# Full hybrid block in raw Bass: stick-breaking attention, gMLP, PEER with a gathered row ring, and PLE, on five hand-synchronised engines

A Trainium2 kernel in raw Bass, reviewed for correctness before it was run.

## The reference

~~~python
import math
import jax, jax.numpy as jnp
from jax import lax
import numpy as np
D_MODEL = 1024
BATCH = 1
SEQ = 512
DEPTH = 1
ATTN_HEADS = 8
ATTN_HEAD_DIM = 64
ATTN_WIDTH = ATTN_HEADS * ATTN_HEAD_DIM
GMLP_GROUPS = 8
GMLP_GROUP_DIM = 64
GMLP_WIDTH = GMLP_GROUPS * GMLP_GROUP_DIM
MIX_WIDTH = ATTN_WIDTH + GMLP_WIDTH
IN_COLS = 3 * ATTN_WIDTH + 2 * GMLP_WIDTH
Q_BLOCK = 128
GMLP_CHUNK = 128
PEER_HEADS = 8
PEER_N_KEYS = 128
PEER_N_EXPERTS = PEER_N_KEYS * PEER_N_KEYS
PEER_QUERY_DIM = 256
PEER_HALF = PEER_QUERY_DIM // 2
PEER_TOPK = 16
PEER_TOKEN_BLOCK = 128
PLE_DIM = 256
LN_EPS = 1e-5
DEEPNORM_ALPHA = (2.0 * DEPTH) ** 0.25
DEEPNORM_BETA = (8.0 * DEPTH) ** -0.25
kernel_name = "hybrid_sb_attn_gmlp_peer_deepnorm"
def layer_norm(x, g, b):
    xf = x.astype(jnp.float32)
    mu = jnp.mean(xf, axis=-1, keepdims=True)
    var = jnp.mean(jnp.square(xf - mu), axis=-1, keepdims=True)
    y = (xf - mu) * lax.rsqrt(var + LN_EPS)
    return (y * g.astype(jnp.float32) + b.astype(jnp.float32)).astype(x.dtype)
def rms_norm(x, g):
    xf = x.astype(jnp.float32)
    y = xf * lax.rsqrt(jnp.mean(jnp.square(xf), axis=-1, keepdims=True) + LN_EPS)
    return (y * g.astype(jnp.float32)).astype(x.dtype)
def stick_breaking_attention(q, k, v):
    B, S, H, dh = q.shape
    nb = S // Q_BLOCK
    qh = q.transpose(0, 2, 1, 3)
    kh = k.transpose(0, 2, 1, 3)
    vh = v.transpose(0, 2, 1, 3)
    q_blocks = qh.reshape(B, H, nb, Q_BLOCK, dh).transpose(2, 0, 1, 3, 4)
    starts = jnp.arange(nb, dtype=jnp.int32) * Q_BLOCK
    scale = 1.0 / math.sqrt(dh)
    s_idx = jnp.arange(S, dtype=jnp.int32)
    def block(args):
        qb, start = args
        z = jnp.einsum('bhtd,bhsd->bhts', qb, kh).astype(jnp.float32) * scale
        t_idx = start + jnp.arange(Q_BLOCK, dtype=jnp.int32)
        mask = s_idx[None, :] < t_idx[:, None]
        log_beta = jax.nn.log_sigmoid(z)
        log_1m_beta = jnp.where(mask, jax.nn.log_sigmoid(-z), 0.0)
        suffix = lax.cumsum(log_1m_beta, axis=3, reverse=True) - log_1m_beta
        a = jnp.where(mask, jnp.exp(log_beta + suffix), 0.0)
        return jnp.einsum('bhts,bhsd->bhtd', a.astype(vh.dtype), vh)
    out = lax.map(block, (q_blocks, starts))
    return out.transpose(1, 0, 3, 2, 4).reshape(B, S, H * dh)
def gmlp_spatial_gating(u, v, vn_g, vn_b, w_s, b_s):
    B, S, _ = v.shape
    nc = S // GMLP_CHUNK
    v = layer_norm(v, vn_g, vn_b)
    vc = v.reshape(B, nc, GMLP_CHUNK, GMLP_GROUPS, GMLP_GROUP_DIM)
    causal = jnp.tril(jnp.ones((GMLP_CHUNK, GMLP_CHUNK), dtype=w_s.dtype))
    mixed = jnp.einsum('gts,bcsgd->bctgd', w_s * causal[None], vc)
    mixed = mixed + b_s.T[None, None, :, :, None]
    return u * mixed.reshape(B, S, GMLP_WIDTH)
def peer(x, w_q, sub_keys, u_tab, v_tab):
    B, S, D = x.shape
    q = (x @ w_q).reshape(B, S, PEER_HEADS, 2, PEER_HALF)
    scores = jnp.einsum('bshpk,hpnk->bshpn', q, sub_keys).astype(jnp.float32)
    s1, i1 = lax.top_k(scores[:, :, :, 0, :], PEER_TOPK)
    s2, i2 = lax.top_k(scores[:, :, :, 1, :], PEER_TOPK)
    cand = (s1[..., :, None] + s2[..., None, :]).reshape(B, S, PEER_HEADS, PEER_TOPK * PEER_TOPK)
    top_s, top_c = lax.top_k(cand, PEER_TOPK)
    ia = top_c // PEER_TOPK
    ib = top_c % PEER_TOPK
    ids = (jnp.take_along_axis(i1, ia, axis=-1) * PEER_N_KEYS
           + jnp.take_along_axis(i2, ib, axis=-1))
    gates = jax.nn.softmax(top_s, axis=-1).astype(x.dtype)
    T = B * S
    nblk = T // PEER_TOKEN_BLOCK
    xt = x.reshape(nblk, PEER_TOKEN_BLOCK, D)
    idt = ids.reshape(nblk, PEER_TOKEN_BLOCK, PEER_HEADS, PEER_TOPK)
    gt = gates.reshape(nblk, PEER_TOKEN_BLOCK, PEER_HEADS, PEER_TOPK)
    def block(args):
        xb, idb, gb = args
        ue = jnp.take(u_tab, idb, axis=0)
        h = jnp.einsum('thkd,td->thk', ue, xb)
        act = gb * jax.nn.gelu(h, approximate=False)
        ve = jnp.take(v_tab, idb, axis=0)
        return jnp.einsum('thk,thkd->td', act, ve)
    out = lax.map(block, (xt, idt, gt))
    return out.reshape(B, S, D)
def setup_inputs(seed: int = 0) -> dict:
    key = jax.random.key(seed)
    ks = jax.random.split(key, 24)
    f32 = jnp.float32
    n = lambda k, shape, s: jax.random.normal(k, shape, f32) * s
    L = DEPTH
    return {
        "x": n(ks[0], (BATCH, SEQ, D_MODEL), 1.0),
        "p": n(ks[1], (DEPTH, BATCH, SEQ, PLE_DIM), 1.0),
        "w_in": n(ks[2], (L, D_MODEL, IN_COLS), D_MODEL ** -0.5),
        "attn_out_g": 1.0 + n(ks[3], (L, ATTN_WIDTH), 0.05),
        "gmlp_vn_g": 1.0 + n(ks[4], (L, GMLP_WIDTH), 0.05),
        "gmlp_vn_b": n(ks[5], (L, GMLP_WIDTH), 0.02),
        "gmlp_ws": n(ks[6], (L, GMLP_GROUPS, GMLP_CHUNK, GMLP_CHUNK), GMLP_CHUNK ** -0.5),
        "gmlp_bs": 1.0 + n(ks[7], (L, GMLP_GROUPS, GMLP_CHUNK), 0.1),
        "gmlp_out_g": 1.0 + n(ks[8], (L, GMLP_WIDTH), 0.05),
        "w_out": n(ks[9], (L, MIX_WIDTH, D_MODEL), MIX_WIDTH ** -0.5 * DEEPNORM_BETA),
        "ln1_g": 1.0 + n(ks[10], (L, D_MODEL), 0.05),
        "ln1_b": n(ks[11], (L, D_MODEL), 0.02),
        "peer_wq": n(ks[12], (L, D_MODEL, PEER_HEADS * PEER_QUERY_DIM), D_MODEL ** -0.5),
        "peer_subkeys": n(ks[13], (L, PEER_HEADS, 2, PEER_N_KEYS, PEER_HALF), PEER_HALF ** -0.5),
        "peer_u": n(ks[14], (L, PEER_N_EXPERTS, D_MODEL), D_MODEL ** -0.5),
        "peer_v": n(ks[15], (L, PEER_N_EXPERTS, D_MODEL), DEEPNORM_BETA),
        "ln2_g": 1.0 + n(ks[16], (L, D_MODEL), 0.05),
        "ln2_b": n(ks[17], (L, D_MODEL), 0.02),
        "ple_wproj": n(ks[18], (L, PLE_DIM, D_MODEL), PLE_DIM ** -0.5 * DEEPNORM_BETA),
        "ple_wgate": n(ks[19], (L, D_MODEL, D_MODEL), D_MODEL ** -0.5),
        "ple_bgate": n(ks[20], (L, D_MODEL), 0.02),
        "ln3_g": 1.0 + n(ks[21], (L, D_MODEL), 0.05),
        "ln3_b": n(ks[22], (L, D_MODEL), 0.02),
    }
def reference(x, p, w_in, attn_out_g, gmlp_vn_g, gmlp_vn_b, gmlp_ws, gmlp_bs, gmlp_out_g, w_out,
              ln1_g, ln1_b, peer_wq, peer_subkeys, peer_u, peer_v, ln2_g, ln2_b,
              ple_wproj, ple_wgate, ple_bgate, ln3_g, ln3_b):
    B, S, D = x.shape
    for i in range(DEPTH):
        h = x @ w_in[i]
        q, k, v, gu, gv = jnp.split(
            h, [ATTN_WIDTH, 2 * ATTN_WIDTH, 3 * ATTN_WIDTH, 3 * ATTN_WIDTH + GMLP_WIDTH], axis=-1)
        hs = (B, S, ATTN_HEADS, ATTN_HEAD_DIM)
        attn = stick_breaking_attention(q.reshape(hs), k.reshape(hs), v.reshape(hs))
        attn = rms_norm(attn, attn_out_g[i])
        gm = gmlp_spatial_gating(jax.nn.gelu(gu, approximate=False), jax.nn.gelu(gv, approximate=False),
                                 gmlp_vn_g[i], gmlp_vn_b[i], gmlp_ws[i], gmlp_bs[i])
        gm = rms_norm(gm, gmlp_out_g[i])
        mix = jnp.concatenate([attn, gm], axis=-1) @ w_out[i]
        x = layer_norm(DEEPNORM_ALPHA * x + mix, ln1_g[i], ln1_b[i])
        ffn = peer(x, peer_wq[i], peer_subkeys[i], peer_u[i], peer_v[i])
        x = layer_norm(DEEPNORM_ALPHA * x + ffn, ln2_g[i], ln2_b[i])
        gate = jax.nn.sigmoid(x @ ple_wgate[i] + ple_bgate[i])
        ple = gate * (p[i] @ ple_wproj[i])
        x = layer_norm(DEEPNORM_ALPHA * x + ple, ln3_g[i], ln3_b[i])
    return x
_drawn_inputs = setup_inputs
def setup_inputs(seed=0):
    import zlib
    import numpy as np
    out = dict(_drawn_inputs(seed))
    spreads = {}
    factors = {'gmlp_vn_b': 3.793, 'ln2_b': 2.969, 'ple_bgate': 29.207, 'ln3_b': 2.835}
    for name, (base, spread) in spreads.items():
        noise = np.random.default_rng([zlib.crc32(name.encode()), seed]).standard_normal(out[name].shape)
        drawn = base * np.exp(spread * noise) if base else spread * noise
        out[name] = __import__('jax').numpy.asarray(drawn.astype(out[name].dtype))
    for name, factor in factors.items():
        out[name] = (out[name] * factor).astype(out[name].dtype)
    return out
~~~

## The kernel

A first version; none has passed the check yet.

The kernel runs the whole layer in fp32 with explicit semaphores. Attention keeps keys on partitions, so the suffix sums of the stick-breaking weights become triangular matmuls accumulated onto the scores in PSUM. PEER runs as 32 head-by-token-tile units. While one unit's expert rows stream through an eight-slot ring into diagonal matmuls, the next unit's query, top-k and gates are prepared. One SBUF arena is laid out twice, for mixing and then for PEER and PLE, and the last head overlaps PLE and the final norms with the remaining units.

~~~python
import math
from contextlib import ExitStack
import numpy as np
import concourse.bass as bass
from concourse import mybir
FP32 = mybir.dt.float32
U32 = mybir.dt.uint32
I32 = mybir.dt.int32
ALU = mybir.AluOpType
ACT = mybir.ActivationFunctionType
AX = mybir.AxisListType
P = 128
D = 1024
S = 512
NT = S // P
KD = D // P
AH, DH = 8, 64
AW = AH * DH
G = 8
WB = AW // P
PH, TOPK, NKEY = 8, 16, 128
QD = 256
PLE = 256
EPS = 1e-5
ALPHA = 2.0 ** 0.25
QSCALE = 1.0 / math.sqrt(DH)
NEG = -3.0e38
RING = 8
GRP = 4
NG = TOPK // GRP
RANK_STEPS = 18
HEAD_STEPS = NT * (RANK_STEPS + 1)
DIAGS = 4
HALF = D // 2
ZOFF = {0: 0, 1: 512, 3: 896, 2: 1024}
ZCOLS = 1280
def zlen(s):
    return S - P * s
class Counter:
    def __init__(self, sem):
        self.sem, self.n, self.base = sem, 0, 0
    def inc(self, instruction, by=1):
        instruction.then_inc(self.sem, by)
        self.n += by
def hold(eng, sem, value, passed):
    eng.wait_ge(sem, value)
    eng.sem_inc(passed, 1)
def build(nc, a, out):
    ctx = ExitStack()
    with ctx:
        def sb(name, shape, dt=FP32):
            return ctx.enter_context(nc.sbuf_tensor(name, shape, dt))
        def sem(name):
            return ctx.enter_context(nc.semaphore(name))
        x1 = sb("x1", [P, NT, D])
        x1T = sb("x1T", [P, KD, S])
        wq_head = sb("wq_head", [P, KD, QD])
        subk = sb("subk", [P, PH * 2 * NKEY])
        ident = sb("ident", [P, P])
        neg_tri = sb("neg_tri", [P, P])
        neg_one = sb("neg_one", [P, P])
        ones = sb("ones", [P, 1])
        iota16 = sb("iota16", [P, TOPK])
        gA = sb("gA", [P, WB])
        gG = sb("gG", [P, WB])
        stats = sb("stats", [P, 4, 6])
        aggr = sb("aggr", [P, 4, 2])
        var_e = sb("var_e", [P, 8])
        std = sb("std", [P, 8])
        rinv = sb("rinv", [P, 8])
        rtmp = sb("rtmp", [P, 8])
        rstd = sb("rstd", [P, 8])
        rsn = sb("rsn", [P, 2 * NT])
        arena = sb("arena", [P, 36864])
        at = [0]
        def take(n):
            at[0] += n
            return arena[:, at[0] - n:at[0]]
        ring_w = take(8192)
        wgrp = [ring_w[:, 0:4096], ring_w[:, 4096:8192]]
        w_out = ring_w.rearrange("p (c n) -> p c n", c=8)
        ln1_g, ln1_b = take(D), take(D)
        xT_flat = take(4096)
        xT = xT_flat.rearrange("p (k s) -> p k s", k=KD)
        squares = xT_flat.rearrange("p (c s) -> p c s", c=8)
        qk_flat = take(4096)
        qT = qk_flat[:, 0:2048].rearrange("p (b s) -> p b s", b=WB)
        kT = qk_flat[:, 2048:4096].rearrange("p (b s) -> p b s", b=WB)
        x_nat = qk_flat.rearrange("p (t d) -> p t d", t=NT)
        guT = take(2048).rearrange("p (b s) -> p b s", b=WB)
        v_tok = take(2048).rearrange("p (t c) -> p t c", t=NT)
        gv = take(2048).rearrange("p (t c) -> p t c", t=NT)
        attnT = take(2048).rearrange("p (b s) -> p b s", b=WB)
        gmT = take(2048).rearrange("p (b s) -> p b s", b=WB)
        wsT = take(1024).rearrange("p (g t) -> p g t", g=G)
        vn_g, vn_b = take(AW), take(AW)
        bs_b = take(AW).rearrange("p (b t) -> p b t", b=WB)
        e_buf = take(2 * ZCOLS).rearrange("p (i n) -> p i n", i=2)
        l_buf = take(2 * ZCOLS).rearrange("p (i n) -> p i n", i=2)
        at[0] = 0
        rows = take(RING * 2 * D).rearrange("p (r n) -> p r n", r=RING)
        acc = take(NT * D).rearrange("p (t d) -> p t d", t=NT)
        w_gate = take(KD * D).rearrange("p (k n) -> p k n", k=KD)
        w_proj = take(2 * D).rearrange("p (k n) -> p k n", k=2)
        ln2_g, ln2_b, ln3_g, ln3_b, b_gate = (take(D) for _ in range(5))
        pT = take(2 * S).rearrange("p (k s) -> p k s", k=2)
        assert at[0] <= 36864
        qs = sb("qs", [P, QD])
        left = sb("left", [P, 2, NKEY])
        top = sb("top", [P, 2, TOPK])
        topi = sb("topi", [P, 2, TOPK], U32)
        topf = sb("topf", [P, 2, TOPK])
        cand = sb("cand", [P, TOPK * TOPK])
        cleft = sb("cleft", [P, TOPK * TOPK])
        best = sb("best", [P, 2, TOPK])
        besti = sb("besti", [P, TOPK], U32)
        nib = sb("nib", [P, 2, TOPK], U32)
        nibf = sb("nibf", [P, 2, TOPK])
        hot = sb("hot", [P, 2, TOPK, TOPK])
        pick = sb("pick", [P, 2, TOPK])
        ids = sb("ids", [P, 2, TOPK], I32)
        negmax = sb("negmax", [P, 2])
        expv = sb("expv", [P, 2, TOPK])
        esum = sb("esum", [P, 2])
        erec = sb("erec", [P, 2])
        gates = sb("gates", [P, 2, TOPK])
        hid = sb("hid", [P, 2, TOPK])
        gel = sb("gel", [P, 2, TOPK])
        actv = sb("actv", [P, 2, TOPK])
        diag = sb("diag", [P, DIAGS, P])
        ps = ctx.enter_context(nc.psum_tensor("ps", [P, 8, 512], FP32))
        psf = ps[:, :, :].rearrange("p b n -> p (b n)")
        xT_in = sem("xT_in")
        w_in = [sem(f"w_in{i}") for i in range(8)]
        small_in = sem("small_in")
        wout_in = [sem("wout_in0"), sem("wout_in1")]
        x_in = sem("x_in")
        ln1_in = sem("ln1_in")
        subk_in = sem("subk_in")
        wq_in = sem("wq_in")
        tail_in = sem("tail_in")
        const_ready = sem("const_ready")
        ws_masked = sem("ws_masked")
        proj_done = sem("proj_done")
        act_evac = sem("act_evac")
        dve_evac = sem("dve_evac")
        z_done = sem("z_done")
        log_ready = sem("log_ready")
        l_ready = sem("l_ready")
        l_masked = sem("l_masked")
        arg_done = sem("arg_done")
        a_ready = sem("a_ready")
        a_masked = sem("a_masked")
        av_done = sem("av_done")
        attn_sq = sem("attn_sq")
        attn_scaled = sem("attn_scaled")
        gvn_ready = sem("gvn_ready")
        mixed_done = sem("mixed_done")
        gm_ready = sem("gm_ready")
        gm_out = sem("gm_out")
        ssq_done = sem("ssq_done")
        rms_ready = sem("rms_ready")
        wout_done = sem("wout_done")
        pa_scaled = sem("pa_scaled")
        x1_ready = sem("x1_ready")
        x1_tr = sem("x1_tr")
        x1T_ready = sem("x1T_ready")
        var_ready = sem("var_ready")
        std_ready = sem("std_ready")
        dve_at = sem("dve_at")
        act_at = sem("act_at")
        q_done = sem("q_done")
        qs_ready = sem("qs_ready")
        score_done = sem("score_done")
        score_used = sem("score_used")
        ids_ready = sem("ids_ready")
        exp_ready = sem("exp_ready")
        gates_ready = sem("gates_ready")
        rows_in = [sem(f"rows_in{i}") for i in range(RING)]
        dots_done = sem("dots_done")
        gel_ready = sem("gel_ready")
        actv_ready = sem("actv_ready")
        diag_ready = sem("diag_ready")
        slot_free = sem("slot_free")
        sum_free = sem("sum_free")
        x2_ready = sem("x2_ready")
        x2_tr = sem("x2_tr")
        x2T_ready = sem("x2T_ready")
        ple_done = sem("ple_done")
        gate_in = sem("gate_in")
        gate_ready = sem("gate_ready")
        ple_used = sem("ple_used")
        out_ready = sem("out_ready")
        out_done = sem("out_done")
        dve_passed = sem("dve_passed")
        pool_passed = sem("pool_passed")
        block = ctx.enter_context(nc.Block())
        @block.sync
        def _(sp):
            sp.dma_start(xT, a["xT"][:, :, :]).then_inc(xT_in, 16)
            for b in range(WB):
                sp.dma_start(wgrp[0][:, b * D:(b + 1) * D],
                             a["w_q"][:, b * D:(b + 1) * D]).then_inc(w_in[b], 16)
            sp.dma_start(wgrp[1], a["w_k"][:, :]).then_inc(w_in[4], 16)
            sp.dma_start(wsT, a["wsT"][:, :, :]).then_inc(small_in, 16)
            sp.dma_start(vn_g, a["gmlp_vn_g"][0, :].partition_broadcast(P)).then_inc(small_in, 16)
            sp.dma_start(vn_b, a["gmlp_vn_b"][0, :].partition_broadcast(P)).then_inc(small_in, 16)
            for half in range(2):
                sp.dma_start(bs_b[half * DH:(half + 1) * DH, :, :],
                             a["gmlp_bs"][0].rearrange("(b h) t -> h b t", h=2)[half]
                             .partition_broadcast(DH)).then_inc(small_in, 16)
            sp.dma_start(gA[:, :], a["gA"][:, :]).then_inc(small_in, 16)
            sp.dma_start(gG[:, :], a["gG"][:, :]).then_inc(small_in, 16)
            sp.dma_start(subk[:, :], a["subk"][:, :]).then_inc(subk_in, 16)
            sp.dma_start(wq_head[:, :, :], a["wq"][0]).then_inc(wq_in, 16)
            sp.wait_ge(proj_done, 4)
            sp.dma_start(wgrp[0], a["w_gv"][:, :]).then_inc(w_in[5], 16)
            sp.wait_ge(proj_done, 8)
            sp.dma_start(wgrp[1], a["w_gu"][:, :]).then_inc(w_in[6], 16)
            sp.wait_ge(proj_done, 12)
            sp.dma_start(wgrp[0], a["w_v"][:, :]).then_inc(w_in[7], 16)
            sp.dma_start(ln1_g, a["ln1_g"][0, :].partition_broadcast(P)).then_inc(ln1_in, 16)
            sp.dma_start(ln1_b, a["ln1_b"][0, :].partition_broadcast(P)).then_inc(ln1_in, 16)
            sp.wait_ge(proj_done, 16)
            sp.dma_start(w_out[:, 4:8, :], a["w_out"][:, 4:8, :]).then_inc(wout_in[1], 16)
            sp.wait_ge(proj_done, 20)
            sp.dma_start(w_out[:, 0:4, :], a["w_out"][:, 0:4, :]).then_inc(wout_in[0], 16)
            sp.wait_ge(arg_done, AH)
            sp.dma_start(x_nat, a["x"][:, :, :]).then_inc(x_in, 16)
            sp.wait_ge(x1T_ready, NT)
            for dst, src in ((w_gate, a["w_gate"][:, :, :]), (w_proj, a["w_proj"][:, :, :]), (pT, a["pT"][:, :, :])):
                sp.dma_start(dst, src).then_inc(tail_in, 16)
            for dst, name in ((ln2_g, "ln2_g"), (ln2_b, "ln2_b"), (ln3_g, "ln3_g"), (ln3_b, "ln3_b"),
                              (b_gate, "ple_bgate")):
                sp.dma_start(dst, a[name][0, :].partition_broadcast(P)).then_inc(tail_in, 16)
            with sp.Fori(0, PH - 1) as h:
                sp.wait_ge(q_done, h * NT + NT)
                sp.dma_start(wq_head[:, :, :], a["wq"][bass.ds(h + 1, 1)].rearrange("h p k n -> (h p) k n"))\
                  .then_inc(wq_in, 16)
            for t in range(NT):
                sp.wait_ge(out_ready, t + 1)
                sp.dma_start(out[0, t * P:(t + 1) * P, :], acc[:, t, :]).then_inc(out_done, 16)
            sp.wait_ge(out_done, 16 * NT)
        @block.gpsimd
        def _(pool):
            nc.gpsimd.memset(ident[:, :], 0.0).then_inc(const_ready, 1)
            nc.gpsimd.memset(neg_tri[:, :], -1.0).then_inc(const_ready, 1)
            nc.gpsimd.memset(neg_one[:, :], -1.0).then_inc(const_ready, 1)
            nc.gpsimd.memset(ones[:, :], 1.0).then_inc(const_ready, 1)
            nc.gpsimd.iota(iota16[:, :], pattern=[[1, TOPK]], base=0, channel_multiplier=0,
                           allow_small_or_imprecise_dtypes=True).then_inc(const_ready, 1)
            pool.wait_ge(const_ready, 5)
            nc.gpsimd.affine_select(out=ident[:, :], in_=ident[:, :], compare_op=ALU.not_equal, fill=1.0,
                                    base=0, pattern=[[-1, P]], channel_multiplier=1).then_inc(const_ready, 1)
            nc.gpsimd.affine_select(out=neg_tri[:, :], in_=neg_tri[:, :], compare_op=ALU.is_ge, fill=0.0,
                                    base=0, pattern=[[-1, P]], channel_multiplier=1).then_inc(const_ready, 1)
            pool.wait_ge(small_in, 16 * 7)
            nc.gpsimd.affine_select(out=wsT, in_=wsT, compare_op=ALU.is_ge, fill=0.0, base=0,
                                    pattern=[[0, G], [1, P]], channel_multiplier=-1).then_inc(ws_masked, 1)
            def keep_past(buf, s, done, last):
                blk = buf[:, ZOFF[s]:ZOFF[s] + P]
                i = nc.gpsimd.affine_select(out=blk, in_=blk, compare_op=ALU.is_gt, fill=0.0, base=0,
                                            pattern=[[1, P]], channel_multiplier=-1)
                i.then_inc(done, 1)
            for h in range(AH + 1):
                if h < AH:
                    pool.wait_ge(l_ready, h + 1)
                    for s in range(NT):
                        keep_past(l_buf[:, h % 2, :], s, l_masked, s == NT - 1)
                if h >= 1:
                    pool.wait_ge(a_ready, h)
                    for s in range(NT):
                        keep_past(e_buf[:, (h - 1) % 2, :], s, a_masked, s == NT - 1)
            def gather_unit(u, t):
                pool.wait_ge(ids_ready, u + 1)
                for c in range(TOPK):
                    hold(pool, slot_free, u * TOPK + c + 1, pool_passed)
                    nc.gpsimd.indirect_dma_start(
                        out=rows[:, c % RING, :], out_offset=None, in_=a["uv"][:, :],
                        in_offset=bass.IndirectOffsetOnAxis(ap=ids[:, t % 2, c:c + 1], axis=0),
                    ).then_inc(rows_in[c % RING], 16)
            with pool.Fori(0, PH) as h:
                for t in range(NT):
                    gather_unit(h * NT + t, t)
        @block.tensor
        def _(pe):
            mm = nc.tensor.matmul
            def project_T(blk, w, j):
                for k in range(KD):
                    i = mm(ps[:, blk % 8, :], w[:, j * D + k * P:j * D + (k + 1) * P], xT[:, k, :],
                           start=(k == 0), stop=(k == KD - 1))
                i.then_inc(proj_done, 1)
            def project_tok(blk, w, t):
                for k in range(KD):
                    i = mm(ps[:, blk % 8, :], xT[:, k, t * P:(t + 1) * P], w[:, k * AW:(k + 1) * AW],
                           start=(k == 0), stop=(k == KD - 1))
                i.then_inc(proj_done, 1)
            pe.wait_ge(xT_in, 16)
            for b in range(WB):
                pe.wait_ge(w_in[b], 16)
                project_T(b, wgrp[0], b)
            pe.wait_ge(w_in[4], 16)
            for b in range(WB):
                project_T(4 + b, wgrp[1], b)
            pe.wait_ge(w_in[5], 16)
            for t in range(NT):
                pe.wait_ge(act_evac, t + 1)
                project_tok(8 + t, wgrp[0], t)
            pe.wait_ge(w_in[6], 16)
            for b in range(WB):
                pe.wait_ge(dve_evac, b + 1)
                project_T(12 + b, wgrp[1], b)
            pe.wait_ge(w_in[7], 16)
            for t in range(NT):
                pe.wait_ge(act_evac, 4 + t + 1)
                project_tok(16 + t, wgrp[0], t)
            def z_cols(h, s, n0=0):
                base = (h % 2) * 3 * 512 + ZOFF[s]
                return psf[:, base + n0:base + zlen(s)]
            def scores(h, s, start):
                r = slice(DH * (h % 2), DH * (h % 2) + DH)
                return mm(z_cols(h, s), kT[r, h // 2, s * P:(s + 1) * P], qT[r, h // 2, s * P:S],
                          start=start, stop=False, skip_group_check=True)
            def open_scores(h):
                if h >= 2:
                    pe.wait_ge(a_ready, h - 1)
                for s in (0, 1, 3, 2):
                    i = scores(h, s, s != 3)
                i.then_inc(z_done, 1)
            pe.wait_ge(act_evac, 12)
            pe.wait_ge(dve_evac, 8)
            pe.wait_ge(const_ready, 7)
            open_scores(0)
            for h in range(AH):
                if h + 1 < AH:
                    open_scores(h + 1)
                pe.wait_ge(l_masked, NT * (h + 1))
                for s in (0, 1, 3, 2):
                    for j in range(s, NT):
                        n0 = (j - s) * P
                        i = mm(z_cols(h, s, n0), (neg_tri if j == s else neg_one)[:, :],
                               l_buf[:, h % 2, ZOFF[j]:ZOFF[j] + zlen(j)], start=False,
                               stop=(j == NT - 1), skip_group_check=True)
                i.then_inc(arg_done, 1)
                pe.wait_ge(a_masked, NT * (h + 1))
                if h >= 4 and h % 2 == 0:
                    pe.wait_ge(attn_sq, h // 2 - 1)
                    pe.wait_ge(attn_scaled, h // 2 - 1)
                r = slice(DH * (h % 2), DH * (h % 2) + DH)
                for s in range(NT):
                    i = mm(ps[r, 6 + (h // 2) % 2, s * P:S], v_tok[:, s, h * DH:(h + 1) * DH],
                           e_buf[:, h % 2, ZOFF[s]:ZOFF[s] + zlen(s)], start=(s == 0), stop=(s == NT - 1),
                           skip_group_check=True)
                i.then_inc(av_done, 1)
            pe.wait_ge(ws_masked, 1)
            pe.wait_ge(gvn_ready, 1)
            for b in range(WB):
                for g in (2 * b, 2 * b + 1):
                    r = slice(DH * (g % 2), DH * (g % 2) + DH)
                    for t in range(NT):
                        i = mm(ps[r, b, t * P:(t + 1) * P], gv[:, t, g * DH:(g + 1) * DH], wsT[:, g, :],
                               start=(t == 0), stop=True, skip_group_check=True)
                i.then_inc(mixed_done, 1)
            pe.wait_ge(attn_sq, WB)
            for kind in range(2):
                if kind == 1:
                    pe.wait_ge(gm_out, WB)
                for t in range(NT):
                    for c in range(WB):
                        i = mm(ps[:, 4, kind * NT + t:kind * NT + t + 1],
                               squares[:, kind * WB + c, t * P:(t + 1) * P], ones[:, :],
                               start=(c == 0), stop=(c == WB - 1))
            i.then_inc(ssq_done, 1)
            def project_out(t):
                for kind, src in ((0, attnT), (1, gmT)):
                    for j in range(2):
                        for c in range(WB):
                            i = mm(ps[:, (t % 2) * 4 + 2 * kind + j, :], src[:, c, t * P:(t + 1) * P],
                                   w_out[:, kind * WB + c, j * HALF:(j + 1) * HALF],
                                   start=(c == 0), stop=(c == WB - 1))
                i.then_inc(wout_done, 1)
            def transpose_x1(t):
                pe.wait_ge(x1_ready, t + 1)
                for k in range(KD):
                    i = nc.tensor.transpose(ps[:, (t % 2) * 4 + k // 4, (k % 4) * P:(k % 4 + 1) * P],
                                            x1[:, t, k * P:(k + 1) * P], ident[:, :])
                i.then_inc(x1_tr, 1)
            pe.wait_ge(wout_in[0], 16)
            pe.wait_ge(wout_in[1], 16)
            pe.wait_ge(attn_scaled, WB)
            project_out(0)
            pe.wait_ge(rms_ready, 1)
            for t in range(1, NT):
                if t >= 2:
                    pe.wait_ge(x1T_ready, t - 1)
                project_out(t)
                transpose_x1(t - 1)
            transpose_x1(NT - 1)
            def query(h, t, u):
                if t == 0:
                    pe.wait_ge(wq_in, h * 16 + 16)
                pe.wait_ge(qs_ready, u)
                for half in range(2):
                    for k in range(KD):
                        i = mm(ps[:, 4, half * P:(half + 1) * P], wq_head[:, k, half * P:(half + 1) * P],
                               x1T[:, k, t * P:(t + 1) * P], start=(k == 0), stop=(k == KD - 1))
                i.then_inc(q_done, 1)
            def key_scores(h, t, u):
                pe.wait_ge(qs_ready, u + 1)
                pe.wait_ge(score_used, u)
                for half in range(2):
                    i = mm(ps[:, 5, half * P:(half + 1) * P], qs[:, half * P:(half + 1) * P],
                           subk[:, bass.ds((h * 2 + half) * NKEY, NKEY)], start=True, stop=True)
                i.then_inc(score_done, 1)
            def combine(u, t, c):
                if c == 0:
                    pe.wait_ge(sum_free, u + 1)
                pe.wait_ge(diag_ready, u * TOPK + c + 1)
                for j in range(2):
                    i = mm(ps[:, 2 * (t % 2) + j, :], diag[:, c % DIAGS, :],
                           rows[:, c % RING, D + j * HALF:D + (j + 1) * HALF],
                           start=(c == 0), stop=(c == TOPK - 1))
                i.then_inc(slot_free, 1)
            def x2_transposes(t):
                pe.wait_ge(x2_ready, t + 1)
                if t:
                    pe.wait_ge(ple_used, 2 * t)
                for k in range(KD):
                    i = nc.tensor.transpose(ps[:, 6 + k // 4, (k % 4) * P:(k % 4 + 1) * P],
                                            acc[:, t, k * P:(k + 1) * P], ident[:, :])
                i.then_inc(x2_tr, 1)
            def ple_products(t, j):
                if t == 0 and j == 0:
                    pe.wait_ge(tail_in, 16 * 8)
                if j == 0:
                    pe.wait_ge(x2T_ready, t + 1)
                else:
                    pe.wait_ge(ple_used, 2 * t + 1)
                for k in range(KD):
                    mm(ps[:, 6, :], x1T[:, k, t * P:(t + 1) * P], w_gate[:, k, j * HALF:(j + 1) * HALF],
                       start=(k == 0), stop=(k == KD - 1))
                for k in range(2):
                    i = mm(ps[:, 7, :], pT[:, k, t * P:(t + 1) * P], w_proj[:, k, j * HALF:(j + 1) * HALF],
                           start=(k == 0), stop=(k == 1))
                i.then_inc(ple_done, 1)
            pe.wait_ge(subk_in, 16)
            pe.wait_ge(x1T_ready, NT)
            query(0, 0, 0)
            key_scores(0, 0, 0)
            def unit(h, t, last_head):
                u = h * NT + t
                nxt = (h, t + 1, u + 1) if t + 1 < NT else (h + 1, 0, u + 1)
                more = not (last_head and t == NT - 1)
                if more:
                    query(*nxt)
                for c in range(TOPK):
                    combine(u, t, c)
                    if c == 1 and more:
                        key_scores(*nxt)
                    if last_head and t:
                        if c == 7:
                            x2_transposes(t - 1)
                        if c == 11:
                            ple_products(t - 1, 0)
                        if c == 15:
                            ple_products(t - 1, 1)
            nc.tensor.matmul(ps[:, 7, 0:1], ident[:, :], ones[:, :], start=True, stop=True)\
              .then_inc(slot_free, RING)
            with pe.Fori(0, PH - 1) as h:
                for t in range(NT):
                    unit(h, t, False)
            for t in range(NT):
                unit(PH - 1, t, True)
            x2_transposes(NT - 1)
            ple_products(NT - 1, 0)
            ple_products(NT - 1, 1)
        @block.scalar
        def _(act):
            fn = nc.scalar.activation
            for b in range(WB):
                act.wait_ge(proj_done, b + 1)
                fn(qT[:, b, :], ps[:, b, :], ACT.Copy, scale=QSCALE).then_inc(act_evac, 1)
            for t in range(NT):
                act.wait_ge(proj_done, 8 + t + 1)
                fn(gv[:, t, :], ps[:, t, :], ACT.Gelu).then_inc(act_evac, 1)
            for b in range(WB):
                act.wait_ge(proj_done, 12 + b + 1)
                fn(guT[:, b, :], ps[:, 4 + b, :], ACT.Gelu).then_inc(act_evac, 1)
            stds = Counter(std_ready)
            def sqrt_var(n):
                act.wait_ge(var_ready, stds.n + 1)
                stds.inc(fn(std[:, 0:n], var_e[:, 0:n], ACT.Sqrt))
            sqrt_var(NT)
            for h in range(AH + 1):
                if h < AH:
                    e = e_buf[:, h % 2, :]
                    act.wait_ge(z_done, h + 1)
                    if h >= 2:
                        act.wait_ge(av_done, h - 1)
                    z = psf[:, (h % 2) * 1536:(h % 2) * 1536 + ZCOLS]
                    fn(e, z, ACT.Abs).then_inc(act_at, 1)
                    act.wait_ge(act_at, 2 * h + 1)
                    fn(e, e, ACT.Exp, scale=-1.0).then_inc(act_at, 1)
                    act.wait_ge(act_at, 2 * h + 2)
                    fn(e, e, ACT.Ln, bias=1.0).then_inc(log_ready, 1)
                if h >= 1:
                    g = h - 1
                    act.wait_ge(arg_done, g + 1)
                    fn(e_buf[:, g % 2, :], psf[:, (g % 2) * 1536:(g % 2) * 1536 + ZCOLS], ACT.Exp)\
                        .then_inc(a_ready, 1)
                    if g % 2 == 0 and g >= 2:
                        b = g // 2 - 1
                        act.wait_ge(av_done, g)
                        fn(squares[:, b, :], ps[:, 6 + b % 2, :], ACT.Square).then_inc(attn_sq, 1)
            act.wait_ge(av_done, AH)
            fn(squares[:, WB - 1, :], ps[:, 6 + (WB - 1) % 2, :], ACT.Square).then_inc(attn_sq, 1)
            for b in range(WB):
                act.wait_ge(gm_ready, b + 1)
                fn(squares[:, WB + b, :], guT[:, b, :], ACT.Square)
                fn(gmT[:, b, :], guT[:, b, :], ACT.Copy, scale=gG[:, b:b + 1]).then_inc(gm_out, 1)
            sqrt_var(2 * NT)
            def scaled_attn(t):
                act.wait_ge(wout_done, t + 1)
                act.wait_ge(rms_ready, 1)
                fn(x1[:, t, :], psf[:, (t % 2) * 2048:(t % 2) * 2048 + D], ACT.Copy,
                   scale=rsn[:, t:t + 1]).then_inc(pa_scaled, 1)
            def keep_x1T(t):
                act.wait_ge(x1_tr, t + 1)
                fn(x1T[:, :, t * P:(t + 1) * P],
                   psf[:, (t % 2) * 2048:(t % 2) * 2048 + D].rearrange("p (k n) -> p k n", k=KD),
                   ACT.Copy).then_inc(x1T_ready, 1)
            scaled_attn(0)
            for t in range(NT):
                sqrt_var(1)
                if t + 1 < NT:
                    if t + 1 < 2:
                        scaled_attn(t + 1)
                keep_x1T(t)
                if 2 <= t + 2 < NT:
                    scaled_attn(t + 2)
            def keep_query(u):
                act.wait_ge(q_done, u + 1)
                act.wait_ge(score_done, u)
                fn(qs[:, :], ps[:, 4, 0:QD], ACT.Copy).then_inc(qs_ready, 1)
            def gate_exp(u, t):
                act.wait_ge(ids_ready, u + 1)
                fn(expv[:, t % 2, :], best[:, t % 2, :], ACT.Exp, bias=negmax[:, t % 2:t % 2 + 1],
                   accum_out=esum[:, t % 2:t % 2 + 1]).then_inc(exp_ready, 1)
            def activate(u, t, g):
                i = t % 2
                cols = slice(g * GRP, (g + 1) * GRP)
                act.wait_ge(dots_done, u * TOPK + (g + 1) * GRP)
                if g == 0:
                    act.wait_ge(gates_ready, u + 1)
                fn(gel[:, i, cols], hid[:, i, cols], ACT.Gelu).then_inc(gel_ready, 1)
                act.wait_ge(gel_ready, u * NG + g + 1)
                for c in range(g * GRP, (g + 1) * GRP):
                    fn(actv[:, i, c:c + 1], gel[:, i, c:c + 1], ACT.Copy, scale=gates[:, i, c:c + 1])\
                        .then_inc(actv_ready, 1)
                for c in range(g * GRP, (g + 1) * GRP):
                    act.wait_ge(actv_ready, u * TOPK + c + 1)
                    act.wait_ge(slot_free, u * TOPK + c + 1 + RING - DIAGS)
                    fn(diag[:, c % DIAGS, :], ident[:, :], ACT.Copy, scale=actv[:, i, c:c + 1])\
                        .then_inc(diag_ready, 1)
            def keep_x2T(t):
                act.wait_ge(x2_tr, t + 1)
                fn(x1T[:, :, t * P:(t + 1) * P], psf[:, 3072:4096].rearrange("p (k n) -> p k n", k=KD),
                   ACT.Copy).then_inc(x2T_ready, 1)
            def gate_sigmoid(t, j):
                act.wait_ge(gate_in, 2 * t + j + 1)
                half = x1[:, t, j * HALF:(j + 1) * HALF]
                fn(half, half, ACT.Sigmoid).then_inc(gate_ready, 1)
            keep_query(0)
            gate_exp(0, 0)
            def unit(h, t, last_head):
                u = h * NT + t
                more = not (last_head and t == NT - 1)
                if more:
                    keep_query(u + 1)
                activate(u, t, 0)
                if more:
                    gate_exp(u + 1, t + 1)
                if last_head and t:
                    sqrt_var(1)
                activate(u, t, 1)
                activate(u, t, 2)
                if last_head and t:
                    keep_x2T(t - 1)
                activate(u, t, 3)
                if last_head and t:
                    gate_sigmoid(t - 1, 0)
                    gate_sigmoid(t - 1, 1)
                    sqrt_var(1)
            with act.Fori(0, PH - 1) as h:
                for t in range(NT):
                    unit(h, t, False)
            for t in range(NT):
                unit(PH - 1, t, True)
            sqrt_var(1)
            keep_x2T(NT - 1)
            gate_sigmoid(NT - 1, 0)
            gate_sigmoid(NT - 1, 1)
            sqrt_var(1)
        @block.vector
        def _(dve):
            v = nc.vector
            seen = Counter(dve_at)
            def step(ins):
                seen.inc(ins)
                dve.wait_ge(dve_at, seen.base + seen.n)
            def step_to_max(ins):
                seen.inc(ins)
                hold(dve, dve_at, seen.base + seen.n, dve_passed)
            asked = Counter(var_ready)
            def rsqrt(n, out_):
                dve.wait_ge(std_ready, asked.n)
                step(v.reciprocal(rinv[:, 0:n], std[:, 0:n]))
                step(v.tensor_tensor(rtmp[:, 0:n], rinv[:, 0:n], rinv[:, 0:n], ALU.mult))
                step(v.scalar_tensor_tensor(out=rtmp[:, 0:n], in0=rtmp[:, 0:n], scalar=-0.5, in1=var_e[:, 0:n],
                                            op0=ALU.mult, op1=ALU.mult))
                step(v.scalar_tensor_tensor(out=out_, in0=rtmp[:, 0:n], scalar=1.5, in1=rinv[:, 0:n],
                                            op0=ALU.add, op1=ALU.mult))
            def layer_norm_stats(src):
                for j in range(2):
                    step(v.bn_stats(stats[:, j, :], src[:, j * HALF:(j + 1) * HALF]))
                step(v.bn_aggr(aggr[:, 0, :], stats[:, 0:2, :]))
                asked.inc(v.tensor_scalar_add(var_e[:, 0:1], aggr[:, 0, 1:2], EPS))
            def layer_norm_apply(src, g, b, done):
                rsqrt(1, rstd[:, 0:1])
                step(v.tensor_scalar(src, src, aggr[:, 0, 0:1], rstd[:, 0:1], ALU.subtract, ALU.mult))
                step(v.tensor_tensor(src, src, g, ALU.mult))
                v.tensor_tensor(src, src, b, ALU.add).then_inc(done, 1)
            for b in range(WB):
                dve.wait_ge(proj_done, 4 + b + 1)
                v.tensor_copy(kT[:, b, :], ps[:, 4 + b, :]).then_inc(dve_evac, 1)
            for t in range(NT):
                dve.wait_ge(act_evac, 4 + t + 1)
                step(v.bn_stats(stats[:, t, :], gv[:, t, :]))
                step(v.bn_aggr(aggr[:, t, :], stats[:, t, :]))
            asked.inc(v.tensor_scalar_add(var_e[:, 0:NT], aggr[:, :, 1], EPS))
            for t in range(NT):
                dve.wait_ge(proj_done, 16 + t + 1)
                v.tensor_copy(v_tok[:, t, :], ps[:, t, :]).then_inc(dve_evac, 1)
            rsqrt(NT, rstd[:, 0:NT])
            dve.wait_ge(small_in, 16 * 7)
            def gv_norm(t):
                step(v.tensor_scalar(gv[:, t, :], gv[:, t, :], aggr[:, t, 0:1], rstd[:, t:t + 1],
                                     ALU.subtract, ALU.mult))
                step(v.tensor_tensor(gv[:, t, :], gv[:, t, :], vn_g, ALU.mult))
                i = v.tensor_tensor(gv[:, t, :], gv[:, t, :], vn_b, ALU.add)
                if t == NT - 1:
                    i.then_inc(gvn_ready, 1)
            def take_pair(b):
                dve.wait_ge(attn_sq, b + 1)
                v.tensor_scalar(attnT[:, b, :], ps[:, 6 + b % 2, :], gA[:, b:b + 1], None, ALU.mult)\
                    .then_inc(attn_scaled, 1)
            for h in range(AH):
                z = psf[:, (h % 2) * 1536:(h % 2) * 1536 + ZCOLS]
                if h % 2 == 0 and h < AH:
                    gv_norm(h // 2)
                dve.wait_ge(log_ready, h + 1)
                v.scalar_tensor_tensor(out=l_buf[:, h % 2, :], in0=z, scalar=0.0, in1=e_buf[:, h % 2, :],
                                       op0=ALU.max, op1=ALU.add).then_inc(l_ready, 1)
                if h % 2 == 1 and h >= 3:
                    take_pair(h // 2 - 1)
            take_pair(WB - 1)
            for b in range(WB):
                dve.wait_ge(mixed_done, b + 1)
                m = ps[:, b, :].rearrange("p (t n) -> p t n", t=NT)
                bias = bs_b[:, b, :].unsqueeze(1).to_broadcast([P, NT, P])
                dst = l_buf[:, b % 2, 0:S]
                step(v.tensor_tensor(dst.rearrange("p (t n) -> p t n", t=NT), m, bias, ALU.add))
                v.tensor_tensor(guT[:, b, :], dst, guT[:, b, :], ALU.mult).then_inc(gm_ready, 1)
            dve.wait_ge(ssq_done, 1)
            asked.inc(v.tensor_scalar(var_e[:, 0:2 * NT], ps[:, 4, 0:2 * NT], 1.0 / AW, EPS, ALU.mult, ALU.add))
            rsqrt(2 * NT, rsn[:, :])
            v.tensor_copy(rtmp[:, 0:1], rsn[:, 0:1]).then_inc(rms_ready, 1)
            dve.wait_ge(x_in, 16)
            dve.wait_ge(ln1_in, 32)
            for t in range(NT):
                xt = x1[:, t, :]
                dve.wait_ge(pa_scaled, t + 1)
                step(v.scalar_tensor_tensor(out=xt, in0=x_nat[:, t, :], scalar=ALPHA, in1=xt,
                                            op0=ALU.mult, op1=ALU.add))
                pg = psf[:, (t % 2) * 2048 + D:(t % 2) * 2048 + 2 * D]
                step(v.scalar_tensor_tensor(out=xt, in0=pg, scalar=rsn[:, NT + t:NT + t + 1], in1=xt,
                                            op0=ALU.mult, op1=ALU.add))
                layer_norm_stats(xt)
                layer_norm_apply(xt, ln1_g, ln1_b, x1_ready)
            dve.wait_ge(x1T_ready, NT)
            v.memset(acc, 0.0).then_inc(sum_free, 2)
            def rank(u, t):
                i = t % 2
                hold(dve, score_done, u + 1, dve_passed)
                for half in range(2):
                    s = ps[:, 5, half * NKEY:(half + 1) * NKEY]
                    step_to_max(v.max(out=top[:, half, 0:8], in_=s))
                    v.max_index(out=topi[:, half, 0:8], in_max=top[:, half, 0:8], in_values=s)
                    step_to_max(v.match_replace(out=left[:, half, :], in_to_replace=top[:, half, 0:8], in_values=s,
                                         imm_value=NEG))
                    step_to_max(v.max(out=top[:, half, 8:16], in_=left[:, half, :]))
                    k = v.max_index(out=topi[:, half, 8:16], in_max=top[:, half, 8:16], in_values=left[:, half, :])
                    if half == 0:
                        step_to_max(k)
                    else:
                        k.then_inc(score_used, 1)
                first = top[:, 0, :].unsqueeze(2).to_broadcast([P, TOPK, TOPK])
                second = top[:, 1, :].unsqueeze(1).to_broadcast([P, TOPK, TOPK])
                step(v.tensor_tensor(cand[:, :].rearrange("p (x y) -> p x y", x=TOPK), first, second, ALU.add))
                dve.wait_ge(score_used, u + 1)
                step_to_max(v.tensor_copy(topf[:, :, :], topi[:, :, :]))
                step_to_max(v.max(out=best[:, i, 0:8], in_=cand[:, :]))
                v.max_index(out=besti[:, 0:8], in_max=best[:, i, 0:8], in_values=cand[:, :])
                step_to_max(v.match_replace(out=cleft[:, :], in_to_replace=best[:, i, 0:8], in_values=cand[:, :],
                                     imm_value=NEG))
                step_to_max(v.max(out=best[:, i, 8:16], in_=cleft[:, :]))
                step(v.max_index(out=besti[:, 8:16], in_max=best[:, i, 8:16], in_values=cleft[:, :]))
                v.tensor_scalar(negmax[:, i:i + 1], best[:, i, 0:1], -1.0, None, ALU.mult)
                v.tensor_scalar(nib[:, 0, :], besti[:, :], 4, None, ALU.logical_shift_right)
                step(v.tensor_scalar(nib[:, 1, :], besti[:, :], 15, None, ALU.bitwise_and))
                step(v.tensor_copy(nibf[:, :, :], nib[:, :, :]))
                want = nibf[:, :, :].unsqueeze(3).to_broadcast([P, 2, TOPK, TOPK])
                lanes = iota16[:, :].unsqueeze(1).unsqueeze(1).to_broadcast([P, 2, TOPK, TOPK])
                vals = topf[:, :, :].unsqueeze(2).to_broadcast([P, 2, TOPK, TOPK])
                step(v.tensor_tensor(hot[:, :, :, :], lanes, want, ALU.is_equal))
                step(v.tensor_tensor(hot[:, :, :, :], hot[:, :, :, :], vals, ALU.mult))
                step(v.reduce_sum(pick[:, :, :], hot[:, :, :, :], AX.X))
                v.scalar_tensor_tensor(out=ids[:, i, :], in0=pick[:, 0, :], scalar=float(NKEY), in1=pick[:, 1, :],
                                       op0=ALU.mult, op1=ALU.add).then_inc(ids_ready, 1)
            def norm_gates(u, t):
                i = t % 2
                dve.wait_ge(exp_ready, u + 1)
                step(v.reciprocal(erec[:, i:i + 1], esum[:, i:i + 1]))
                v.tensor_scalar(gates[:, i, :], expv[:, i, :], erec[:, i:i + 1], None, ALU.mult)\
                    .then_inc(gates_ready, 1)
            def dots(u, t, g):
                for c in range(g * GRP, (g + 1) * GRP):
                    r = rows[:, c % RING, 0:D]
                    dve.wait_ge(rows_in[c % RING], u * (16 * TOPK // RING) + 16 * (c // RING + 1))
                    v.tensor_tensor_reduce(out=r, in0=r, in1=x1[:, t, :], scale=1.0, scalar=0.0,
                                           op0=ALU.mult, op1=ALU.add,
                                           accum_out=hid[:, t % 2, c:c + 1]).then_inc(dots_done, 1)
            def add_unit(u, t):
                dve.wait_ge(slot_free, u * TOPK + TOPK + RING)
                b = 2 * (t % 2) * 512
                v.tensor_tensor(acc[:, t % NT, :], psf[:, b:b + D], acc[:, t % NT, :], ALU.add)\
                    .then_inc(sum_free, 1)
            def x2_stats(t):
                dve.wait_ge(sum_free, 2 + NT * PH - NT + t + 1)
                if t == 0:
                    dve.wait_ge(tail_in, 16 * 8)
                step(v.scalar_tensor_tensor(out=acc[:, t, :], in0=x1[:, t, :], scalar=ALPHA, in1=acc[:, t, :],
                                            op0=ALU.mult, op1=ALU.add))
                layer_norm_stats(acc[:, t, :])
            def ple_half(t, j):
                half = x1[:, t, j * HALF:(j + 1) * HALF]
                cols = slice(j * HALF, (j + 1) * HALF)
                dve.wait_ge(ple_done, 2 * t + j + 1)
                v.tensor_tensor(half, ps[:, 6, :], b_gate[:, cols], ALU.add).then_inc(gate_in, 1)
                dve.wait_ge(gate_ready, 2 * t + j + 1)
                v.tensor_tensor(half, ps[:, 7, :], half, ALU.mult).then_inc(ple_used, 1)
                dve.wait_ge(ple_used, 2 * t + j + 1)
                step(v.scalar_tensor_tensor(out=acc[:, t, cols], in0=acc[:, t, cols], scalar=ALPHA, in1=half,
                                            op0=ALU.mult, op1=ALU.add))
            def finish(t):
                ple_half(t, 0)
                ple_half(t, 1)
                layer_norm_stats(acc[:, t, :])
                layer_norm_apply(acc[:, t, :], ln3_g, ln3_b, out_ready)
            rank(0, 0)
            norm_gates(0, 0)
            def unit(h, t, last_head, first_unit=False):
                u = h * NT + t
                more = not (last_head and t == NT - 1)
                dots(u, t, 0)
                if more:
                    rank(u + 1, t + 1)
                if t:
                    add_unit(u - 1, t - 1)
                if last_head and t:
                    x2_stats(t - 1)
                    layer_norm_apply(acc[:, t - 1, :], ln2_g, ln2_b, x2_ready)
                dots(u, t, 1)
                if more:
                    norm_gates(u + 1, t + 1)
                dots(u, t, 2)
                dots(u, t, 3)
                if last_head and t:
                    finish(t - 1)
                if t == NT - 1:
                    add_unit(u, t)
            before = seen.n
            with dve.Fori(0, PH - 1) as h:
                seen.base, seen.n = h * HEAD_STEPS + before, 0
                for t in range(NT):
                    unit(h, t, False)
                assert seen.n == HEAD_STEPS
            seen.base, seen.n = 0, before + HEAD_STEPS * (PH - 1)
            for t in range(NT):
                unit(PH - 1, t, True)
            x2_stats(NT - 1)
            layer_norm_apply(acc[:, NT - 1, :], ln2_g, ln2_b, x2_ready)
            finish(NT - 1)
def kernel(**inputs):
    import concourse.bacc as _bacc
    from concourse.bass_utils import run_bass_kernel_spmd as _run
    f = {k: np.asarray(x) for k, x in inputs.items()}
    def chunks(w):
        return w.reshape(-1, P, w.shape[-1]).transpose(1, 0, 2)
    def blocks(w):
        return w.reshape(KD, P, WB, P).transpose(1, 2, 0, 3).reshape(P, -1)
    w = f["w_in"][0]
    x = f["x"][0]
    arrays = {
        "xT": chunks(x.T),
        "x": x.reshape(NT, P, D).transpose(1, 0, 2),
        "w_q": blocks(w[:, 0:AW]),
        "w_k": blocks(w[:, AW:2 * AW]),
        "w_v": chunks(w[:, 2 * AW:3 * AW]).reshape(P, -1),
        "w_gu": blocks(w[:, 3 * AW:4 * AW]),
        "w_gv": chunks(w[:, 4 * AW:5 * AW]).reshape(P, -1),
        "wsT": f["gmlp_ws"][0].transpose(2, 0, 1),
        "gA": f["attn_out_g"][0].reshape(WB, P).T,
        "gG": f["gmlp_out_g"][0].reshape(WB, P).T,
        "w_out": chunks(f["w_out"][0]),
        "wq": f["peer_wq"][0].reshape(KD, P, PH, QD).transpose(2, 1, 0, 3),
        "subk": f["peer_subkeys"][0].transpose(3, 0, 1, 2).reshape(P, -1),
        "uv": np.concatenate([f["peer_u"][0], f["peer_v"][0]], axis=1),
        "w_gate": chunks(f["ple_wgate"][0]),
        "w_proj": chunks(f["ple_wproj"][0]),
        "pT": chunks(f["p"][0, 0].T),
    }
    for name in ("gmlp_vn_g", "gmlp_vn_b", "gmlp_bs", "ln1_g", "ln1_b", "ln2_g", "ln2_b", "ln3_g", "ln3_b",
                 "ple_bgate"):
        arrays[name] = f[name]
    nc = _bacc.Bacc("TRN2", target_bir_lowering=False, num_devices=1)
    data, aps = {}, {}
    for name, array in arrays.items():
        data[f"in_{name}"] = np.ascontiguousarray(array)
        aps[name] = nc.dram_tensor(f"in_{name}", array.shape, FP32, kind="ExternalInput").ap()
    out = nc.dram_tensor("out_0", (1, S, D), FP32, kind="ExternalOutput").ap()
    build(nc, aps, out)
    return _run(nc, [data], core_ids=[0]).results[0]["out_0"]
~~~

## The check

The check is the build for the chip, then a run in the instruction-level simulator with its race detector on. The run must end, and the outputs must be finite and agree with the reference within bounds. The ways it can end:

A. it passes
B. a data race: two accesses to the same memory (SBUF, PSUM or DRAM) that nothing orders, a PSUM bank conflict among them
C. a semaphore race: a wait that different increments can meet, or an increment or clear that is not ordered with a wait and can change what the wait sees
D. deadlock or hang: instructions wait on each other for ever, whether the build finds the cycle, the simulator stops, or the run times out
E. NaN or inf turns up in an output or on the way
F. wrong values: finite, but they differ from the reference by more than the check allows
G. a read of memory that was never written or still holds another tile's data, or an access out of bounds
H. the build refuses the kernel: no space, an operand or instruction that the hardware rules do not allow, or a check of the builder such as low-precision accumulation
I. the chip stops the program with an error

## The review, before the run

**Space.** The second arena layout ends at exactly 36864 columns (144 KiB). With `x1`, `x1T`, `wq_head`, `subk` and the small tensors the total is about 204 KiB per partition. The Trainium skill's SBUF page gives about 208 KiB usable, so it is tight but fits. About 79 semaphores are used.

**Arena reuse.** `rows` covers the weights, `squares` and part of `x_nat`. The first gather needs `ids_ready` (DVE, after LN1) and `slot_free` (PE, after the output projection). The tail DMAs and the `acc` memset wait `x1T_ready, NT`, which comes after every old reader. `x_nat` replaces `qT`/`kT` after `arg_done, AH`.

**Scores in PSUM.** A head uses 1280 columns over three banks, and no strip crosses a bank. Strip 3 opens with `start=False` in the bank that strip 1 has just cleared, so it overwrites. Under the PSUM page's zero-region rule this is sound, and the later triangular matmuls then add. The gMLP `start=(t == 0)` relies on the same rule. `open_scores(h)` waits `a_ready, h - 1`, which frees the bank set. `e_buf` reuse waits `av_done, h - 1`, and `l_buf` reuse follows from that through `log_ready`. Banks 6 and 7 are guarded by `attn_sq` and `attn_scaled`.

**Attention maths.** The argument is z minus the sum of softplus over s' ≥ s. `neg_tri` keeps p ≥ j, and the mask keeps t > s. Masked entries evaluate to exp(z), which is finite, and are then zeroed.

**Ring.** Let k = 16u + c. `slot_free` starts at 8, so gather k needs combine k−8. Diag k waits for k+5, so it needs combine k−4, matching four diag slots. Each `rows_in` semaphore gains 32 per unit, as its wait says, with only one DMA in flight. Rank u+1 overwrites ids that unit u−1 used; by then `dots(u-1, 3)` has waited for all of that unit's rows.

**Sums.** `sum_free` starts at 2, so `combine(u, 0)` waiting for u+1 means `add_unit(u-2)` has finished. `x2_stats(t)` waits for 31+t, which is add 28+t.

**DVE step counts.** Rank makes 7 + 6 + 5 = 18 counted steps and `norm_gates` makes one. Four units give 76, equal to `HEAD_STEPS`. The register base and the later static base agree. Unstepped `max_index` results are covered by a later counted instruction or by `score_used`.

**Double buffers.** `gates`, `expv`, `best`, `negmax` and `hid` alternate on t%2, and NT is even, so parity survives the head boundary. Each overwrite follows `exp_ready`, `gates_ready` or the ring chain.

**Query path.** Bank 4 is guarded by `qs_ready`, bank 5 by `score_used`, `qs` by `score_done`, and `wq_head` by `q_done`. Eight loads end at 128, the last wait.

**Deadlock in the last head.** DVE finishes LN2 of t−1 before `dots(u, 1)`, so PE's transposes after combine 7 can proceed. ACT copies x2T after group 2, before PE needs it at combine 11. The sigmoids come after group 3, while PE waits at combine 15 only for `ple_used`. The sqrt requests and replies have the same order on both engines.

**DMA semaphores.** `small_in` 7, `ln1_in` 2 and `tail_in` 8 are all waited in full.

**Numerics.** Newton-refined rsqrt, softmax shifted by the maximum, and exact small-integer ids. A near tie in top-k could swap a low-weight expert, which should stay within bounds.

**Least trust.** The seed increments larger than one on compute instructions, `.then_inc(slot_free, RING)` and `.then_inc(sum_free, 2)`, deserve the least trust. So does acceptance of mid-group PSUM reads and of `tensor_tensor_reduce` in place. Nothing in the code contradicts them.

Chances: A 62, B 9, C 3, D 4, E 2, F 6, G 2, H 11, I 1.

Forecast: A

## The result

The version passed the check.

## Why

The run shows that the kernel built, ended, raised no race report and met the bounds. What keeps each risky place right is read from the code. Every broken variant below is not run.

**Scores that share a bank.** In `ZOFF`, strip 1 takes columns 512 to 895 and strip 3 takes 896 to 1023, so both lie in one PSUM bank. `for s in (0, 1, 3, 2):` with `scores(h, s, s != 3)` lets strip 1 clear the bank's written-bits. Strip 3 then finds its bits clear and overwrites. Had strip 3 also started with a clear, strip 1's bits would be gone, and the later triangular matmuls would overwrite its scores instead of adding to them.

**Two sets of score banks.** Head h reuses the banks of head h−2. `pe.wait_ge(a_ready, h - 1)` holds the new scores until ACT's last exponential of head h−2 has read them. It is not the only guard: PE has by then passed its `a_masked` wait for head h−2, and Pool masks that head after its own wait on `a_ready`, so the same order already holds.

**Row ring and diagonal slots.** Number the rows k = 16u + c. The seed `.then_inc(slot_free, RING)` starts the count at 8. The gather waits for k+1, so combine k−8 is done and ring slot k mod 8 is free. The diagonal waits for `u * TOPK + c + 1 + RING - DIAGS`, which is k+5, so combine k−4 is done and one of the four diagonal slots is free. Without `RING - DIAGS` the wait would allow a diagonal to be overwritten before its matmul.

**Row arrival.** Each `rows_in` semaphore gains 32 per unit, and its wait is `u * (16 * TOPK // RING) + 16 * (c // RING + 1)`. The ring permits one gather in flight per semaphore, so the full count means that this row has landed.

**PEER sums.** `v.memset(acc, 0.0).then_inc(sum_free, 2)` supplies two free bank pairs. `pe.wait_ge(sum_free, u + 1)` then means that the sum of unit u−2 has left its banks. For the last head, `2 + NT * PH - NT + t + 1` is 31 + t: two seeds and the 29 + t adds through unit 28 + t.

**DVE's own steps.** `rank` counts 7, 6 and 5 steps and `norm_gates` one, so four units give 76. That equals `HEAD_STEPS`, and `assert seen.n == HEAD_STEPS` guards it at build. The base `h * HEAD_STEPS + before` would drift on later trips if the count were wrong.

**Arena reuse.** The second layout ends at 36864 columns. The tail loads and the `acc` memset wait for `x1T_ready, NT`. The first gather waits for the seed that PE issues after the same wait. `x_nat` replaces `qT` and `kT` only after `sp.wait_ge(arg_done, AH)`.

**Numerics.** The softplus is formed as max(z, 0) plus ln(1 + exp(−|z|)), so its exponential cannot overflow. The softmax subtracts the maximum, and one Newton step follows the square root and reciprocal.

The evidence does not settle how much slack the error bounds had, how close the top-k ties came, or what the extra `dve_passed` and `pool_passed` increments are needed for. No instruction waits on either.

## On a chip

By the Trainium skill's PSUM page, trn2 keeps the written-bits per 32-partition quadrant and column, which agrees with the shared-bank opening of the scores, so that part should carry over. No chip run is shown: small differences in activation tables or fp32 matmul sums could change a near tie in the expert selection, and speed is open.

## The review in hindsight

The forecast was right. The deciding step was to turn each wait into a statement about an earlier event, as in "gather k needs combine k−8" and "Diag k waits for k+5, so it needs combine k−4, matching four diag slots". That closed both rings for all 32 units at once. The check that four units make 76 DVE steps did the same for the runtime loop.

The distrust went to seeds larger than one on compute instructions, PSUM reads in an open group, and `tensor_tensor_reduce` in place. The pass shows that all three were accepted here, the PSUM reads with `skip_group_check=True` on every matmul that writes the scores. The review could only say that no line contradicted them, which is why 11 stayed on H.

One real gap is in the space check: it counts only the second arena layout. The code's `assert at[0] <= 36864` also follows only that layout. The first one ends at 36352 columns, so it fits, but neither the review nor the assertion establishes that.

## What to carry to other kernels

When a semaphore is seeded to describe free slots, rewrite each wait as "event k needs event k minus the depth" and compare that depth with the number of buffers; this kernel has depths of 8, 4 and 2 to check. When a step counter crosses a runtime loop, count the steps of one trip and compare them with the stride of the base. When two accumulation groups are open at once in one PSUM bank and on the same 32-partition quadrants, check that the first matmul issued there is the one that clears the bits (or, on trn2, that a VectorE memset to 0 came first and no matmul clears them), that no later one clears them while a group is open, and that the groups keep to disjoint columns. A clear reaches the quadrants its matmul writes, so it does not serve groups on other quadrants of the bank: the paired heads of banks 6 and 7 here need their own.
